# A change to a kernel

A Trainium2 kernel in raw Bass. Each change is traced through the code before it is run; then its result is given, and at the end why.

## The inputs

From the reference program:

~~~python
D_MODEL = 2048
BATCH = 1
SEQ = 256
DEPTH = 2
N_MIXERS = 2
N_META = 16
BLOCK = 128
WINDOW = 128
A_HEAD_DIM = 64
A_Q_HEADS = D_MODEL // A_HEAD_DIM
A_KV_HEADS = A_Q_HEADS // 8
A_GROUP = A_Q_HEADS // A_KV_HEADS
A_WIDTH = A_Q_HEADS * A_HEAD_DIM
A_KV_WIDTH = A_KV_HEADS * A_HEAD_DIM
A_IN = 2 * A_WIDTH + 2 * A_KV_WIDTH
B_HEAD_DIM = 128
B_HEADS = D_MODEL // B_HEAD_DIM
B_WIDTH = B_HEADS * B_HEAD_DIM
B_IN = 4 * B_WIDTH
B_PAD = BLOCK - N_META
N_BUCKETS = 32
MAX_DISTANCE = 128
N_A_LAYERS = (DEPTH + 1) // 2
N_B_LAYERS = DEPTH // 2
DEEPNORM_ALPHA = (2.0 * DEPTH) ** 0.25
DEEPNORM_BETA = (8.0 * DEPTH) ** -0.25
LN_EPS = 1e-5
NEG = -1e30
kernel_name = "hybrid_swa_sink_stickbreak_deepnorm"
_drawn_inputs = setup_inputs
def setup_inputs(seed: int = 0) -> dict:
    key = jax.random.key(seed)
    ks = jax.random.split(key, 10)
    f32 = jnp.float32
    nrm = jax.random.normal
    x = nrm(ks[0], (BATCH, SEQ, D_MODEL), f32)
    meta_tokens = nrm(ks[1], (N_META, D_MODEL), f32)
    rel_bias = 0.5 * nrm(ks[2], (N_BUCKETS, A_Q_HEADS), f32)
    w_in_a = nrm(ks[3], (N_A_LAYERS, D_MODEL, A_IN), f32) * D_MODEL ** -0.5
    sinks_a = 0.5 * nrm(ks[4], (N_A_LAYERS, A_Q_HEADS), f32)
    w_out_a = nrm(ks[5], (N_A_LAYERS, A_WIDTH, D_MODEL), f32) * (A_WIDTH ** -0.5 * DEEPNORM_BETA)
    w_in_b = nrm(ks[6], (N_B_LAYERS, D_MODEL, B_IN), f32) * D_MODEL ** -0.5
    w_out_b = nrm(ks[7], (N_B_LAYERS, B_WIDTH, D_MODEL), f32) * (B_WIDTH ** -0.5 * DEEPNORM_BETA)
    ln_g = 1.0 + 0.02 * nrm(ks[8], (DEPTH, D_MODEL), f32)
    ln_b = 0.02 * nrm(ks[9], (DEPTH, D_MODEL), f32)
    return {"x": x, "meta_tokens": meta_tokens, "rel_bias": rel_bias,
            "w_in_a": w_in_a, "sinks_a": sinks_a, "w_out_a": w_out_a,
            "w_in_b": w_in_b, "w_out_b": w_out_b, "ln_g": ln_g, "ln_b": ln_b}
def setup_inputs(seed=0):
    import zlib
    import numpy as np
    out = dict(_drawn_inputs(seed))
    spreads = {}
    factors = {'rel_bias': 3.276, 'sinks_a': 35.307}
    for name, (base, spread) in spreads.items():
        noise = np.random.default_rng([zlib.crc32(name.encode()), seed]).standard_normal(out[name].shape)
        drawn = base * np.exp(spread * noise) if base else spread * noise
        out[name] = __import__('jax').numpy.asarray(drawn.astype(out[name].dtype))
    for name, factor in factors.items():
        out[name] = (out[name] * factor).astype(out[name].dtype)
    return out
~~~

## The kernel

This version passes the check below. Parts that the changes do not touch are left out, as marked.

~~~python
import numpy as np
import concourse.bass as bass
from concourse import mybir
from contextlib import ExitStack
D = 2048
META = 16
SEQ = 256
T = META + SEQ
BLK = 128
KT = D // 128
HALF = KT // 2
CW = 256
# ... lines 13 to 18 left out
N_BUCKETS = 32
LOC = 384
TAB = LOC + T
SW = 272 + 144 + 16
# ... lines 23 to 28 stand in the diff
P_B = P_OUT_A + D // CW
B_ITERS = 8
P_OUT_B = P_B + 4 * B_ITERS
N_PAIRS = P_OUT_B + D // CW
# ... lines 33 to 38 stand in the diff
    ALU, ACT, AX = mybir.AluOpType, mybir.ActivationFunctionType, mybir.AxisListType
    with ExitStack() as ctx:
        def sb(name, shape, dt=f32):
            return ctx.enter_context(nc.sbuf_tensor(name, shape, dt))
        def sem(name):
            return ctx.enter_context(nc.semaphore(name))
        raw = sb("raw", [128, RAW_SLOTS, HALF, CW])
        w_hi = sb("w_hi", [128, SPLIT_SLOTS, HALF, CW], f32r)
        w_lo = sb("w_lo", [128, SPLIT_SLOTS, HALF, CW], f32r)
        h = sb("h", [128, KT, T])
        x_hi = sb("x_hi", [128, KT, T], f32r)
        x_lo = sb("x_lo", [128, KT, T], f32r)
# ... lines 51 to 53 left out
        ident_r = sb("ident_r", [128, 128], f32r)
        mask_r = sb("mask_r", [128, 256 + 2 * META], f32r)
# ... lines 56 to 58 left out
        ln_gb = sb("ln_gb", [128, 2, KT])
# ... lines 60 to 64 left out
        small = sb("small", [128, 7, 12])
# ... lines 66 to 68 left out
        work = sb("work", [128, WORK])
        def carve(sizes):
            at, views = 0, {}
            for name, shape in sizes:
                n = int(np.prod(shape))
                v = work[:, at:at + n]
                if len(shape) == 2:
                    v = v.rearrange("p (a b) -> p a b", b=shape[1])
                if len(shape) == 3:
                    v = v.rearrange("p (a b c) -> p a b c", b=shape[1], c=shape[2])
                views[name] = v
                at += n
            assert at <= WORK, (at, WORK)
            return views
        a = carve([("q", (2, T)), ("gate", (2, T)), ("og", (T,)), ("kT", (2, T)), ("V", (2, 256)), ("VL", (256,)),
# ... lines 84 to 90 stand in the diff
        b = carve([("q", (2, SEQ)), ("kT", (2, T)), ("vT", (2, T)), ("V", (2, 384)),
                   ("w", (2, B_Z)), ("sp", (2, B_Z)), ("gate", (2, SEQ)), ("og", (SEQ,))])
        f = carve([("r", (2, D)), ("gb", (2, D))])
        bank = [ctx.enter_context(nc.psum_tensor(f"bank{n}", [128, 512], f32)) for n in range(8)]
        acc = bank[0:2]
        scores = bank[2:4]
        pt_bank, tab_bank, o_a = bank[4:6], bank[6], bank[7]
# ... lines 98 to 110 stand in the diff
        tab_psum, tab_ready, tab_stored, bias_loaded = (sem("tab_psum"), sem("tab_ready"), sem("tab_stored"),
                                                        sem("bias_loaded"))
        sink_ready, q_hi_ready, q_lo_ready = sem("sink_ready"), sem("q_hi_ready"), sem("q_lo_ready")
# ... lines 114 to 118 left out
        gate_exp, o_read, og_hi_ready, og_lo_ready = (sem("gate_exp"), sem("o_read"), sem("og_hi_ready"),
# ... lines 120 to 122 left out
        ln_step, normed, h_offset = sem("ln_step"), sem("normed"), sem("h_offset")
        prepared_rows, mu_copied, rows_centred = sem("prepared_rows"), sem("mu_copied"), sem("rows_centred")
# ... lines 125 to 128 left out
        ht_ready, r_ready, rows_loaded = sem("ht_ready"), sem("r_ready"), sem("rows_loaded")
        summed, fin_step, out_ready, stored = sem("summed"), sem("fin_step"), sem("out_ready"), sem("stored")
        centred, last_full, last_rows = sem("centred"), sem("last_full"), sem("last_rows")
# ... lines 132 to 151 stand in the diff
                    sp.wait_ge(out_ready, 4 * j + c + 1)
                    sp.dma_start(out[j * 128:(j + 1) * 128, c * 512:(c + 1) * 512],
                                 f["r"][:, j, c * 512:(c + 1) * 512]).then_inc(stored, 16)
            sp.wait_ge(stored, 16 * 8)
# ... lines 156 to 184 stand in the diff
                            o = acc[u][:, 0:CW]
# ... lines 186 to 192 stand in the diff
                            last = mm(o, l, r, start=(kt == 0 and n == 0), stop=(kt == KT - 1 and n == 2))
                        if half == 0 and (u, k) == order[-1]:
                            last.then_inc(half_used, 1)
                        if kt == KT - 1:
                            last.then_inc(tile_full[u], 1)
# ... lines 198 to 210 stand in the diff
                for u in range(2):
                    turn_value_a(u)
            def turn_value_a(u):
                pe.wait_ge(tile_free[u], P_V + 1)
                vT = a["gate"][:, u, :]
# ... lines 216 to 222 stand in the diff
                    pe.wait_ge(q_lo_ready, i + 1)
                if u or not (isinstance(i, int) and i == 0):
                    pe.wait_ge(scores_read, 2 * (4 * i + 2 * u))
                for rows, (lo, n), q_cut in ((128, (0, 272), slice(0, 128)), (128, (272, 144), slice(128, 256)),
                                             (16, (416, 16), slice(256, 272))):
                    for step, (q, k) in enumerate(((q_hi, k_hi_cur), (q_hi, k_lo_cur), (q_lo, k_hi_cur))):
                        for h2 in range(2):
                            part = slice(64 * h2, 64 * h2 + 64)
                            m = mm(scores[h2][0:rows, lo:lo + n], q[part, u, q_cut], k[part, 0:n],
                                   start=(step == 0), stop=(step == 2))
                            if rows == 16 and step == 2:
                                m.then_inc(scores_ready, 1)
            def turn_a(i, pair):
                n = 2 * i + pair
                for b in range(2):
# ... lines 238 to 240 left out
                    if b == 0 and not (isinstance(n, int) and n == 0):
                        pe.wait_ge(pt_copied, 2 * n)
# ... lines 243 to 248 stand in the diff
            def value_a(i, pair):
                n = 2 * i + pair
# ... lines 251 to 255 left out
                for step in range(3):
                    for b in range(2):
                        cols = slice(64 * b, 64 * b + 64)
                        x, o = a["pt"][:, b, :], o_a[cols, 0:T]
                        n, l, r = ((T, a["V_cur"][:, 0, cols], x[:, 0:PT_K1]),
                                   (144, a["V_cur"][:, 1, cols], x[:, PT_K1:PT_K2]),
                                   (16, a["VL_cur"][:, cols], x[:, PT_K2:SW]))[step]
# ... lines 263 to 269 stand in the diff
                value_a(i - 1, 0)
                scores_of(i, 0)
# ... lines 272 to 282 left out
            project(P_OUT_A, og_hi, og_lo, ALL, x_from=(og_lo_ready, list(range(KT))), between=last_heads,
                    late=lambda: value_a(A_ITERS - 1, 1))
# ... lines 285 to 301 left out
            m.then_inc(mean_ready, 1)
            for u in range(2):
# ... lines 304 to 309 stand in the diff
                    z, q, k = z_bank[u], b["q"][:, u, :], b["kT"][:, u, :]
                    if u == 0:
                        pe.wait_ge(pt_copied, PT_A + 2 * i)
                    mm(z[:, 0:B_K1], k[:, 0:128], q, start=True, stop=False)
                    mm(z[:, B_K1:B_K2], k[:, 128:256], q[:, B_Q1:SEQ], start=False, stop=False)
                    mm(z[:, B_K2:B_Z], k[:, T - 128:T], q[:, B_Q2:SEQ], start=False, stop=False)
                    mm(z[:, 0:B_Q1], ident_r[:], mask_r[:, 0:B_Q1], start=False, stop=False)
                    mm(z[:, B_K1:B_Z], ident_r[:], mask_r[:, 128:128 + B_Z - B_K1], start=False, stop=True) \
                        .then_inc(z_ready, 1)
            def tails(i):
                add = dict(start=False, stop=True, skip_group_check=True)
# ... lines 321 to 348 left out
            def queries_and_keys_0():
                for half in range(2):
                    for k in range(HALF):
                        kt = half * HALF + k
                        for pair in range(2):
# ... lines 354 to 365 stand in the diff
                                o = banks[u][:, 0:cols.stop - cols.start]
# ... lines 367 to 369 left out
                                last = mm(o, wlo, xh, start=False, stop=(kt == KT - 1))
# ... lines 371 to 374 left out
            def body_b(i):
                P = P_B + 4 * i
                if isinstance(i, int):
                    queries_and_keys_0()
# ... lines 379 to 385 stand in the diff
                project(P + 3, x_hi, x_lo, SEQ_COLS, between=mid)
                attend_b(i)
            body_b(0)
# ... lines 389 to 395 stand in the diff
                    j, tg = n // 4, n % 4
# ... lines 397 to 409 left out
            for u in range(2):
# ... lines 411 to 417 stand in the diff
                        for n, (m, w) in enumerate(terms):
                            last = mm(last_acc[u][P % 2][:, 0:CW], m[:, kt, part], w[:, slot, k, :],
# ... lines 420 to 442 stand in the diff
                A(x_hi[:, cut, :], h[:, cut, :], ACT.Copy).then_inc(x_hi_ready, 1)
            def guess_rstd(y, v, ready, at, done):
                act.wait_ge(ready, at)
# ... lines 446 to 479 stand in the diff
                  pt_bank[u][:, 0:256].rearrange("p (a b) -> p a b", b=128), ACT.Copy).then_inc(v_copied, 1)
                A(a["VL"][0:16, u * 128:(u + 1) * 128], pt_bank[u][0:16, 256:384], ACT.Copy).then_inc(v_copied, 1)
            split_hi(3, 1)
            def queries(P, i):
                if not (isinstance(i, int) and i == 0):
                    act.wait_ge(q_lo_ready, i)
                for u in range(2):
                    evac(P, u, backwards(a["q"][:, u, :]), slice(0, T), A_SCALE)
            def queries_hi(i):
                act.wait_ge(tile_free[1], P_Q0 + 1 if isinstance(i, int) and i == 0 else P_Q0 + 2 * i)
                A(q_hi, a["q"], ACT.Copy).then_inc(q_hi_ready, 1)
            queries(P_Q0, 0)
# ... lines 492 to 502 stand in the diff
                        A(t, t, ACT.Exp, bias=neg_max[0:rows, col:col + 1],
                          accum_out=row_sum[0:rows, col:col + 1]).then_inc(probs_exp, 1)
                A(sink_exp, sink_shift, ACT.Exp).then_inc(probs_exp, 1)
# ... lines 506 to 512 left out
            def gate_tanh(P, i):
                for u in range(2):
                    act.wait_ge(tile_full[u], P + 1)
                    if not (isinstance(i, int) and i == 0):
                        act.wait_ge(o_read, 2 * i)
                    A(a["gate"][:, u, :], acc[u][:, 0:T], ACT.Tanh, scale=0.5).then_inc(gate_exp, 1)
            def gated_hi(i, pair):
# ... lines 520 to 526 stand in the diff
                Pg = P_Q0 + 2 * i
# ... lines 528 to 572 left out
            for u in range(2):
                square(KT - 2, u, tile_free[u], P_B)
# ... lines 575 to 595 stand in the diff
                    split_hi(P + 2, 1)
# ... lines 597 to 599 left out
                    A(b["kT"][:, u, :], k_acc[u][:, 0:T], ACT.Copy).then_inc(tile_free[u], 1)
# ... lines 601 to 617 left out
                for u in range(2):
                    act.wait_ge(sp_ready, 2 * i + u + 1)
                    A(sp_hi[:, u, :], b["sp"][:, u, :], ACT.Copy).then_inc(sp_hi_ready, 1)
# ... lines 621 to 634 stand in the diff
                split_hi(P + 5, 1)
                for u in range(2):
                    act.wait_ge(o_read, O_A + 2 * i + u + 1)
# ... lines 638 to 655 left out
        def _(dve):
# ... lines 657 to 664 stand in the diff
                cut = slice(*X_PARTS[n])
                dve.wait_ge(x_hi_ready, n + 1)
                V.tensor_tensor(x_lo[:, cut, :], h[:, cut, :], x_hi[:, cut, :].bitcast(f32), ALU.subtract) \
                 .then_inc(x_lo_ready, 1)
# ... lines 669 to 695 stand in the diff
            V.tensor_tensor(setup["tab"][0:32, 0:LOC], tab_bank[0:32, 0:LOC], setup["mask"][0:32, 0:LOC],
                            ALU.add).then_inc(tab_ready, 1)
            V.tensor_tensor(setup["tab"][0:32, LOC:TAB], o_a[0:32, 0:T], setup["mask"][0:32, LOC:TAB],
                            ALU.add).then_inc(tab_ready, 1)
            V.tensor_scalar(neg_sink, setup["sink"], -1.0, None, ALU.mult).then_inc(sink_ready, 1)
# ... lines 701 to 708 stand in the diff
            dve.wait_ge(consts_ready, 4)
# ... lines 710 to 832 left out
            V.tensor_tensor(ln["pair"], h[:, 0, :], h[:, 1, :], ALU.add).then_inc(pair_sum, 1)
# ... lines 834 to 856 left out
            V.tensor_tensor(ln["mu2"], ln["mu"], ln["mu"], ALU.mult).then_inc(ln_step, 1)
            dve.wait_ge(ln_step, 3)
# ... lines 859 to 903 stand in the diff
                for n, (z, w, s) in enumerate(parts):
                    dve.wait_ge(sp_ln, 2 * i + n + 1)
                    V.scalar_tensor_tensor(s, z, 0.0, w, ALU.max, ALU.add).then_inc(sp_ready, 1)
                for u in range(2):
# ... lines 908 to 916 stand in the diff
                split_lo(P + 4, 1)
# ... lines 918 to 920 left out
                    V.tensor_scalar(b["gate"][:, u, :], b["gate"][:, u, :], 1.0, None, ALU.add) \
# ... lines 922 to 925 left out
                    V.tensor_tensor(b["gate"][:, u, :], acc[u][:, 0:SEQ], b["gate"][:, u, :], ALU.mult) \
# ... lines 927 to 994 left out
            token_newton(1)
# ... lines 996 to 1001 stand in the diff
            pool.dma_start(setup["consts"], consts[:, 0:6, :]).then_inc(setup_loaded, 16)
            pool.dma_start(setup["sink"], sinks.to_broadcast([128, A_ITERS * 12])).then_inc(setup_loaded, 16)
# ... lines 1004 to 1016 left out
                pool.tensor_copy(k_hi_cur, a["kT"][:, ax, :]).then_inc(k_staged, 1)
# ... lines 1018 to 1029 left out
                pool.tensor_tensor(k_lo_cur, a["kT"][:, ax, :], k_hi_cur.bitcast(f32), ALU.subtract) \
# ... lines 1031 to 1038 left out
                pool.tensor_copy(a["V_cur"], V4[:, :, ax, :]).then_inc(v_staged, 1)
                pool.tensor_copy(a["VL_cur"][0:16, :], VL4[0:16, ax, :]).then_inc(v_staged, 1)
# ... lines 1041 to 1049 stand in the diff
def both(ap, apart):
    (p, n), (step, count) = ap.ap
    return bass.AP(ap.tensor, ap.offset, [[p, n], [apart, 2], [step, count]])
def half_slot(P):
    if isinstance(P, int):
        return P % 2
    return P.guaranteed_mod_val % 2
def ln_gb_at(ln_gb, n, t):
    return ln_gb[:, n, t:t + 1] if isinstance(t, int) else ln_gb[:, n, bass.ds(t, 1)]
# ... lines 1059 to 1062 left out
def kernel(**inputs):
# ... lines 1064 to 1068 left out
    rel = np.asarray(inputs["rel_bias"])
# ... lines 1070 to 1078 left out
    cols = [w_a[:, 2048:2304], w_a[:, 2304:2560], qa[:, 0:CW], qa[:, CW:2 * CW]]
# ... lines 1080 to 1082 left out
            cols.append(qa[:, (i + 2) * CW:(i + 3) * CW])
    cols += [w_oa[feats][:, i * CW:(i + 1) * CW] for i in range(8)]
# ... lines 1085 to 1092 stand in the diff
    tab_mask = np.zeros((32, TAB), np.float32)
    tab_mask[:, :LOC] = np.where((d_loc >= 0) & (d_loc < BLK), 0.0, NEG)[None, :]
# ... lines 1095 to 1099 left out
    arrays = {
# ... lines 1101 to 1103 left out
        "sinks": np.concatenate([np.tile(sinks[heads[4 * i:4 * i + 4]], 3) for i in range(8)])[None, :],
# ... lines 1105 to 1113 left out
    table = nc.dram_tensor("bias_table", (32, TAB), f32, kind="Internal")
# ... lines 1115 to 1119 left out
~~~

## The check

Each version is built for the chip and then run in the instruction-level simulator with its race detector on. The run must end, and the outputs must be finite and agree with the reference within bounds. A version can fail by a data race, a semaphore race, a deadlock, NaN or inf, wrong values, a read of memory that it has not written, or a refusal by the build. The simulator fills memory that was never written with NaN and refuses most reads of bytes that still belong to an earlier tile. The race detector takes semaphore waits and drains, with what follows from them, as order. Queue order serves between TensorE's matmuls and transposes, except in the row-tile case below; on another engine it does not order a compute instruction's write after an earlier compute instruction's read, whatever the distance. It also counts as data races, when nothing orders them, two engines on one PSUM bank and 32-partition quadrant, reads included; two matmuls from different row tiles of one tiling mode into one bank and quadrant; and two Pool instructions in which different Q7 cores both read or both write the same 16 partitions, the cores being counted from each operand's start partition. A wait on an engine's compute instruction covers its earlier compute instructions. Most reads of SBUF or PSUM bytes last written under another tensor's name are refused, padding included.

## Change 1, to the kernel above

~~~diff
--- before.py
+++ after.py
@@ -23,6 +23,8 @@
 PT_M, PT_K1, PT_T, PT_K2 = 256, 272, 400, 416
 B_K1, B_K2, B_Z = 256, 400, 416
 B_Q1, B_Q2 = BLK - META, SEQ - META
+SPINS = 38
+LN_SINGLE = 3
 P_K, P_V, P_Q0 = 0, 1, 2
 A_ITERS = 8
 P_OUT_A = P_Q0 + 2 * A_ITERS
@@ -33,6 +35,7 @@
 N_CHUNKS = 2 * N_PAIRS
 RAW_SLOTS = 2
 SPLIT_SLOTS = 4
+SPINS_0 = 15
 WORK = 2 * 2 * D
 def trunk(nc, xT, chunks, rel_bias, sinks, onehot, tab_mask, consts, ln_cols, ln_rows, table, out):
     f32, f32r = mybir.dt.float32, mybir.dt.float32r
@@ -84,7 +87,7 @@
                    ("V_cur", (2, 128)), ("VL_cur", (128,)), ("bias", (4, SW)), ("t", (4, SW)),
                    ("pt", (2, SW)), ("neg_sink", (A_ITERS * 12,))])
         neg_sink = a["neg_sink"]
-        setup = carve([("skip", (4000,)), ("onehot", (TAB,)), ("mask", (TAB,)), ("rel", (N_BUCKETS,)),
+        setup = carve([("skip", (2 * HALF * CW,)), ("onehot", (TAB,)), ("mask", (TAB,)), ("rel", (N_BUCKETS,)),
                        ("consts", (6, 128)), ("tab", (TAB,)), ("sink", (A_ITERS * 12,))])
         ln = carve([("skip", (3400,)), ("shift", (T,)), ("pair", (T,)), ("c_sum", (T,)), ("sq_sum", (T,)),
                     ("sq", (2, T)), ("mu", (T,)), ("mu2", (T,)), ("rstd", (T,)), ("var", (T,))])
@@ -98,13 +101,16 @@
         z_bank, o_b = bank[2:4], bank[5:7]
         last_acc = (bank[2:4], bank[4:6])
         k_acc_0 = bank[5:7]
+        v_acc = bank[2:4]
+        v_acc_0 = (bank[4], bank[7])
+        spin_bank = bank[7]
         raw_loaded = [sem(f"raw_loaded{s}") for s in range(RAW_SLOTS)]
         hi_ready, lo_ready, half_used = sem("hi_ready"), sem("lo_ready"), sem("half_used")
         tile_full = [sem("tile_full0"), sem("tile_full1")]
         tile_free = [sem("tile_free0"), sem("tile_free1")]
         x_loaded = [sem(f"x_loaded{n}") for n in range(5)]
-        first_loaded = [sem(f"first_loaded{n}") for n in range(6)]
-        first_hi, first_lo = sem("first_hi"), sem("first_lo")
+        kv_loaded = [sem(f"kv_loaded{n}") for n in range(9)]
+        kv_hi, kv_lo = sem("kv_hi"), sem("kv_lo")
         consts_loaded, setup_loaded, consts_ready = sem("consts_loaded"), sem("setup_loaded"), sem("consts_ready")
         banks_cleared = sem("banks_cleared")
         x_hi_ready, x_lo_ready = sem("x_hi_ready"), sem("x_lo_ready")
@@ -132,20 +138,45 @@
         PT_A, PV_A, O_A = 2 * 2 * A_ITERS, 4 * A_ITERS, 2 * A_ITERS
         block = ctx.enter_context(nc.Block())
         X_PARTS = ((0, 2), (2, 4), (4, 8), (8, 12), (12, 16))
-        X_A = len(X_PARTS)
-        W_PARTS = ((0, 0, 2), (0, 2, 4), (0, 4, 6), (0, 6, 8), (1, 0, 4), (1, 4, 8))
+        X_A, X_EARLY = len(X_PARTS), 2
+        KV_PARTS = ((0, 1), (1, 2), (2, 4), (4, 6), (6, 8))
+        KV_1_PARTS = ((2, 0, 4), (2, 4, 8), (3, 0, 4), (3, 4, 8))
+        kv_raw = raw.rearrange("p s k c -> p (s k c)").rearrange("p (k s c) -> p k s c", s=2, c=CW)
+        kv_1_raw = [None, None] + [work[:, n * HALF * CW:(n + 1) * HALF * CW].rearrange("p (k c) -> p k c", c=CW)
+                                   for n in range(2)]
+        KV_ORDER = [[0, 1], [2], [3, 4], [5], [6, 7, 8]]
+        def kv_views(n):
+            if n < len(KV_PARTS):
+                lo, hi = KV_PARTS[n]
+                r = kv_raw[:, lo:hi, :, :]
+                h, l = (w[:, 0:2, lo:hi, :].rearrange("p s k c -> p k s c") for w in (w_hi, w_lo))
+                return r, h, l
+            chunk, lo, hi = KV_1_PARTS[n - len(KV_PARTS)]
+            return kv_1_raw[chunk][:, lo:hi, :], w_hi[:, chunk, lo:hi, :], w_lo[:, chunk, lo:hi, :]
         @block.sync
         def _(sp):
             def load(n, slot):
                 sp.dma_start(raw[:, slot, :, :].rearrange("p t c -> p (t c)"), chunks[n]) \
                   .then_inc(raw_loaded[slot], 16)
-            for n, (chunk, lo, hi) in enumerate(W_PARTS):
-                loaded = first_loaded[n] if hi < HALF else raw_loaded[chunk]
-                sp.dma_start(raw[:, chunk, lo:hi, :].rearrange("p t c -> p (t c)"),
-                             chunks[chunk][:, lo * CW:hi * CW]).then_inc(loaded, 16)
-            with sp.Fori(1, N_CHUNKS // RAW_SLOTS) as r:
+            for n, cut in enumerate(X_PARTS):
+                if n >= X_EARLY:
+                    sp.dma_start(h[:, slice(*cut), :], xT[:, slice(*cut), :]).then_inc(x_loaded[n], 16)
+                for m in KV_ORDER[n]:
+                    if m < len(KV_PARTS):
+                        lo, hi = KV_PARTS[m]
+                        src = chunks[lo // 4][:, (lo % 4) * 2 * CW:(lo % 4 + hi - lo) * 2 * CW]
+                        dst = kv_raw[:, lo:hi, :, :].rearrange("p k s c -> p (k s c)")
+                    else:
+                        chunk, lo, hi = KV_1_PARTS[m - len(KV_PARTS)]
+                        src, dst = chunks[chunk][:, lo * CW:hi * CW], \
+                            kv_1_raw[chunk][:, lo:hi, :].rearrange("p k c -> p (k c)")
+                    sp.dma_start(dst, src).then_inc(kv_loaded[m], 16)
+            for s in range(RAW_SLOTS):
+                sp.wait_ge(kv_lo, (3, 5)[s])
+                load(2 * RAW_SLOTS + s, s)
+            with sp.Fori(3, N_CHUNKS // RAW_SLOTS) as r:
                 for s in range(RAW_SLOTS):
-                    sp.wait_ge(lo_ready, RAW_SLOTS * (r - 1) + s + 1)
+                    sp.wait_ge(lo_ready, RAW_SLOTS * (r - 1) + s - 3)
                     load(RAW_SLOTS * r + s, s)
             for j in range(2):
                 for c in range(4):
@@ -156,29 +187,20 @@
         @block.tensor
         def _(pe):
             mm = nc.tensor.matmul
-            def project(P, m_hi, m_lo, cols, x_from=None, between=None, token_major=False, k_outer=False,
-                        late=None):
+            def project(P, m_hi, m_lo, cols, x_from=None, between=None, token_major=False, late=None,
+                        banks=None, free_at=None):
                 for half in range(2):
-                    first_pair = isinstance(P, int) and P == 0
-                    if not first_pair:
-                        pe.wait_ge(lo_ready, 2 * P + half + 1)
+                    pe.wait_ge(lo_ready, 2 * P + half - 3)
                     slot = 2 * half_slot(P) + half
                     order = [(u, k) for u in range(2) for k in range(HALF)]
-                    if k_outer and half == 0:
-                        order.sort(key=lambda uk: uk[1])
                     for u, k in order:
                         kt = half * HALF + k
                         if late and (half, u, k) == (1, 0, 4):
                             late()
-                        if kt == 0 and not (isinstance(P, int) and P == 0):
-                            pe.wait_ge(tile_free[u], P)
+                        if kt == 0 and not banks:
+                            pe.wait_ge(tile_free[u], P if free_at is None else free_at)
                         if x_from and u == 0 and kt in x_from[1]:
                             pe.wait_ge(x_from[0], x_from[1].index(kt) + 1)
-                        if first_pair and u == 0:
-                            for n, (chunk, lo, hi) in enumerate(W_PARTS):
-                                if (chunk, lo) == (half, k):
-                                    pe.wait_ge(*((lo_ready, chunk + 1) if hi == HALF
-                                                 else (first_lo, n + 1 - chunk)))
                         whi, wlo = w_hi[:, slot, k, :], w_lo[:, slot, k, :]
                         part = slice(u * 128, u * 128 + 128)
                         if token_major:
@@ -186,7 +208,7 @@
                             terms = ((m_hi[:, kt, part], whi), (m_lo[:, kt, part], whi),
                                      (m_hi[:, kt, part], wlo))
                         else:
-                            o = acc[u][:, 0:cols.stop - cols.start]
+                            o = (banks or acc)[u][:, 0:cols.stop - cols.start]
                             terms = ((whi[:, part], m_hi[:, kt, cols]), (whi[:, part], m_lo[:, kt, cols]),
                                      (wlo[:, part], m_hi[:, kt, cols]))
                         for n, (l, r) in enumerate(terms):
@@ -198,13 +220,50 @@
                     if half == 0 and between:
                         between()
             ALL, SEQ_COLS = slice(0, T), slice(META, T)
-            project(P_K, x_hi, x_lo, ALL, x_from=(x_lo_ready, [lo for lo, _ in X_PARTS]), k_outer=True)
-            pe.wait_ge(setup_loaded, 16 * 5)
-            mm(tab_bank[0:32, 0:LOC], setup["rel"][0:32, :], setup["onehot"][0:32, 0:LOC],
-               start=True, stop=True)
-            mm(o_a[0:32, 0:T], setup["rel"][0:32, :], setup["onehot"][0:32, LOC:TAB],
-               start=True, stop=True).then_inc(tab_psum, 1)
-            project(P_V, x_hi, x_lo, ALL)
+            zeros = small.rearrange("p a b -> p (a b)")
+            pe.wait_ge(sink_ready, 1)
+            for _ in range(SPINS_0):
+                mm(o_a[0:84, 0:84], zeros, zeros, start=True, stop=True)
+            def first_terms(chunk, u, k):
+                kt = k + HALF * (chunk // 2)
+                o = (acc, v_acc)[chunk % 2][u][:, 0:T]
+                whi, wlo = (w[:, chunk, k, u * 128:u * 128 + 128] for w in (w_hi, w_lo))
+                mm(o, whi, x_hi[:, kt, :], start=(kt == 0), stop=False)
+                mm(o, whi, x_lo[:, kt, :], start=False, stop=False)
+                return mm(o, wlo, x_hi[:, kt, :], start=False, stop=(kt == KT - 1))
+            def x_arrived(kt):
+                if kt in [lo for lo, _ in X_PARTS]:
+                    pe.wait_ge(x_lo_ready, [lo for lo, _ in X_PARTS].index(kt) + 1)
+            for k in range(HALF):
+                x_arrived(k)
+                if k in [lo for lo, _ in KV_PARTS]:
+                    pe.wait_ge(kv_lo, [lo for lo, _ in KV_PARTS].index(k) + 1)
+                for chunk in range(2):
+                    for u in range(2):
+                        last = first_terms(chunk, u, k)
+            last.then_inc(half_used, 1)
+            for k in range(HALF):
+                x_arrived(HALF + k)
+                if k % 4 == 0:
+                    pe.wait_ge(kv_lo, len(KV_PARTS) + 1 + k // 4)
+                for u in range(2):
+                    last = first_terms(2, u, k)
+                    if k == HALF - 1:
+                        last.then_inc(tile_full[u], 1)
+            for u in range(2):
+                for k in range(HALF):
+                    if u == 0 and k % 4 == 0:
+                        pe.wait_ge(kv_lo, len(KV_PARTS) + 3 + k // 4)
+                    last = first_terms(3, u, k)
+                    if (u, k) == (0, 0):
+                        last.then_inc(half_used, 1)
+                last.then_inc(tile_full[u], 1)
+            def table():
+                pe.wait_ge(setup_loaded, 16 * 5)
+                mm(tab_bank[0:32, 0:LOC], setup["rel"][0:32, :], setup["onehot"][0:32, 0:LOC],
+                   start=True, stop=True)
+                mm(o_a[0:32, 0:T], setup["rel"][0:32, :], setup["onehot"][0:32, LOC:TAB],
+                   start=True, stop=True).then_inc(tab_psum, 1)
             def values_a():
                 pe.wait_ge(banks_cleared, 2)
                 pe.wait_ge(consts_loaded, 16 * 3)
@@ -216,7 +275,7 @@
                 nc.tensor.transpose(pt_bank[u][:, 0:128], vT[:, 0:128], ident[:])
                 nc.tensor.transpose(pt_bank[u][:, 128:256], vT[:, 128:256], ident[:])
                 nc.tensor.transpose(pt_bank[u][0:16, 256:384], vT[:, 256:272], ident[:]).then_inc(vt_ready, 1)
-            project(P_Q0, x_hi, x_lo, ALL, between=values_a)
+            project(P_Q0, x_hi, x_lo, ALL, between=values_a, late=table, free_at=P_K + 1)
             def scores_of(i, u):
                 if u == 0:
                     pe.wait_ge(k_staged, 2 * (i + 1))
@@ -243,6 +302,8 @@
                     nc.tensor.transpose(x[:, 0:128], t[:, 0:128], ident[:])
                     nc.tensor.transpose(x[:, 128:PT_M], t[:, 272:400], ident[:])
                     nc.tensor.transpose(x[:, PT_K1:PT_T], t[:, 128:256], ident[:])
+                for b in range(2):
+                    x, t = pt_bank[b], a["t"][:, 2 * pair + b, :]
                     mm(x[0:16, PT_M:PT_K1], t[:, 416:432], ident[:, 0:16], start=True, stop=True)
                     mm(x[0:16, PT_T:PT_K2], t[:, 400:416], ident[:, 0:16], start=True, stop=True)
                     mm(x[0:16, PT_K2:SW], t[:, 256:272], ident[:, 0:16], start=True, stop=True).then_inc(pt_ready, 1)
@@ -263,7 +324,8 @@
                         m = mm(o[:, 0:n], l, r, start=(step == 0), stop=(step == 2))
                         if step == 2:
                             m.then_inc(pv_done, 1)
-            project(P_Q0 + 1, x_hi, x_lo, ALL, between=lambda: [scores_of(0, u) for u in range(2)])
+            project(P_Q0 + 1, x_hi, x_lo, ALL, between=lambda: scores_of(0, 0),
+                    late=lambda: scores_of(0, 1))
             def body_a(i, last):
                 Pg = P_Q0 + 2 * i
                 project(Pg, x_hi, x_lo, ALL, between=lambda: turn_a(i - 1, 0))
@@ -304,6 +366,10 @@
                 pe.wait_ge(sq_ready, KT - 1 + u)
                 m = mm(bank[3][:, 0:T], mean_w[:], ln["sq"][:, u, :], start=False, stop=(u == 1))
             m.then_inc(mean_ready, 1)
+            pe.wait_ge(consts_ready, 4)
+            pe.wait_ge(o_read, O_A)
+            for _ in range(SPINS):
+                mm(spin_bank[:, 0:256], ident_r[:], mask_r[:, 0:256], start=True, stop=True)
             def scores_b(i):
                 for u in range(2):
                     pe.wait_ge(tile_free[u], P_B + 4 * i + 2)
@@ -354,12 +420,14 @@
                             P = P_B + pair
                             slot = 2 * half_slot(P) + half
                             if k == 0:
-                                pe.wait_ge(lo_ready, 2 * P + half + 1)
+                                pe.wait_ge(lo_ready, 2 * P + half - 3)
                             if kt == 0:
                                 for u in range(2):
                                     pe.wait_ge(*((tile_free[u], P_B), (pt_copied, PT_A))[pair])
-                            if pair == 0:
+                            if pair == 0 and kt < 2 * LN_SINGLE:
                                 pe.wait_ge(x_lo_ready, X_A + kt + 1)
+                            elif pair == 0 and kt % 2 == 0:
+                                pe.wait_ge(x_lo_ready, X_A + LN_SINGLE + kt // 2 + 1)
                             for u in range(2):
                                 whi, wlo = (w[:, slot, k, u * 128:u * 128 + 128] for w in (w_hi, w_lo))
                                 cols, banks = ((SEQ_COLS, acc), (ALL, k_acc_0))[pair]
@@ -379,7 +447,8 @@
                 else:
                     project(P, x_hi, x_lo, SEQ_COLS)
                     project(P + 1, x_hi, x_lo, ALL)
-                project(P + 2, x_hi, x_lo, ALL, between=lambda: scores_b(i))
+                project(P + 2, x_hi, x_lo, ALL, between=lambda: scores_b(i),
+                        banks=v_acc_0 if isinstance(i, int) else None)
                 def mid():
                     tails(i)
                     turn_values(i)
@@ -389,7 +458,7 @@
             with pe.Fori(1, B_ITERS) as i:
                 body_b(i)
             def residual_rows():
-                pe.wait_ge(h_offset, 1)
+                pe.wait_ge(h_offset, KT)
                 pe.wait_ge(o_read, O_A + KT)
                 pe.wait_ge(pt_copied, PT_A + 2 * B_ITERS)
                 for n in range(8):
@@ -411,7 +480,7 @@
                 for P in (N_PAIRS - 2, N_PAIRS - 1):
                     for kt in range(KT):
                         if u == 0 and kt % HALF == 0:
-                            pe.wait_ge(lo_ready, 2 * P + kt // HALF + 1)
+                            pe.wait_ge(lo_ready, 2 * P + kt // HALF - 3)
                         slot, k = 2 * half_slot(P) + kt // HALF, kt % HALF
                         part = slice(u * 128, u * 128 + 128)
                         terms = ((og_hi, w_hi), (og_lo, w_hi), (og_hi, w_lo))
@@ -420,23 +489,22 @@
                                       start=(kt == 0 and n == 0), stop=(kt == KT - 1 and n == 2))
                     last.then_inc(last_full, 1)
         def wait_slot_free(eng, P, half):
-            if isinstance(P, int) and P < 2:
-                return
             eng.wait_ge(half_used if half == 0 else tile_full[1], P - 1)
         @block.scalar
         def _(act):
             A = nc.scalar.activation
+            for n, cut in enumerate(X_PARTS[:X_EARLY]):
+                act.dma_start(h[:, slice(*cut), :], xT[:, slice(*cut), :]).then_inc(x_loaded[n], 16)
             nc.scalar.preload_act_table_set("exp_and_others")
-            for n, cut in enumerate(X_PARTS):
-                act.dma_start(h[:, slice(*cut), :], xT[:, slice(*cut), :]).then_inc(x_loaded[n], 16)
             def split_hi(P, half):
                 slot = 2 * half_slot(P) + half
-                act.wait_ge(raw_loaded[half], 16 * (P + 1))
+                act.wait_ge(raw_loaded[half], 16 * (P - 1))
                 wait_slot_free(act, P, half)
                 A(w_hi[:, slot, :, :], raw[:, half, :, :], ACT.Copy).then_inc(hi_ready, 1)
             def evac(P, u, dst, cols, scale=1.0):
                 act.wait_ge(tile_full[u], P + 1)
-                A(dst, acc[u][:, cols], ACT.Copy, scale=scale).then_inc(tile_free[u], 1)
+                src = v_acc if isinstance(P, int) and P == P_V else acc
+                A(dst, src[u][:, cols], ACT.Copy, scale=scale).then_inc(tile_free[u], 1)
             def x_part(n):
                 act.wait_ge(x_loaded[n], 16)
                 cut = slice(*X_PARTS[n])
@@ -446,34 +514,26 @@
                 A(y, v, ACT.Ln).then_inc(rs_guess, 1)
                 act.wait_ge(rs_guess, done + 1)
                 A(y, y, ACT.Exp, scale=-0.5).then_inc(rs_guess, 1)
-            def first_part_hi(n):
-                chunk, lo, hi = W_PARTS[n]
-                last = hi == HALF
-                act.wait_ge(raw_loaded[chunk] if last else first_loaded[n], 16)
-                A(w_hi[:, chunk, lo:hi, :], raw[:, chunk, lo:hi, :], ACT.Copy) \
-                    .then_inc(hi_ready if last else first_hi, 1)
-            for n in range(3):
+            def kv_part_hi(n):
+                act.wait_ge(kv_loaded[n], 16)
+                r, h_part, _ = kv_views(n)
+                A(h_part, r, ACT.Copy).then_inc(kv_hi, 1)
+            for n in range(X_A):
                 x_part(n)
-                first_part_hi(n)
-            first_part_hi(3)
-            x_part(3)
-            first_part_hi(4)
-            first_part_hi(5)
-            x_part(4)
-            split_hi(1, 0)
-            split_hi(1, 1)
+                for m in KV_ORDER[n]:
+                    kv_part_hi(m)
+            split_hi(2, 0)
+            for u in range(2):
+                evac(P_K, u, a["kT"][:, u, :], slice(0, T))
+            split_hi(2, 1)
+            for u in range(2):
+                evac(P_V, u, a["gate"][:, u, :], slice(0, T))
+            split_hi(3, 0)
             act.wait_ge(setup_loaded, 16 * 5)
             flat = setup["consts"].rearrange("p a b -> p (a b)")
             for dst, lo, n in ((ident_r, 0, 128), (mask_r, 128, 256 + 2 * META), (neg_upper_r, 512, 128),
                                (neg_ones_r, 640, 128)):
                 A(dst[:], flat[:, lo:lo + n], ACT.Copy).then_inc(consts_ready, 1)
-            for u in range(2):
-                evac(P_K, u, a["kT"][:, u, :], slice(0, T))
-            split_hi(2, 0)
-            split_hi(2, 1)
-            for u in range(2):
-                evac(P_V, u, a["gate"][:, u, :], slice(0, T))
-            split_hi(3, 0)
             for u in range(2):
                 act.wait_ge(vt_ready, u + 1)
                 A(a["V"][:, :, u * 128:(u + 1) * 128],
@@ -492,11 +552,9 @@
             queries_hi(0)
             split_hi(4, 0)
             split_hi(4, 1)
-            def exps(i, between=None):
+            def exps(i):
                 act.wait_ge(shift_step, 2 * (i + 1))
                 for c in range(4):
-                    if between and c == 1:
-                        between()
                     for s, (lo, n, rows) in enumerate(((0, 272, 128), (272, 144, 128), (416, 16, 16))):
                         col = 4 * s + c
                         t = a["t"][0:rows, c, lo:lo + n]
@@ -520,7 +578,8 @@
                 act.wait_ge(o_read, 2 * i + pair + 1)
                 A(og_hi[:, 2 * i + pair, :], a["og"], ACT.Copy).then_inc(og_hi_ready, 1)
             split_hi(5, 0)
-            exps(0, between=lambda: queries(P_Q0 + 1, 1))
+            queries(P_Q0 + 1, 1)
+            exps(0)
             queries_hi(1)
             split_hi(5, 1)
             def body_a(i, last):
@@ -575,21 +634,28 @@
             act.wait_ge(mean_ready, 2)
             A(ln["mu"], bank[2][:, 0:T], ACT.Copy).then_inc(mu_copied, 1)
             guess_rstd(ln["rstd"], ln["var"], ln_step, 4, 0)
-            def rounded(n):
-                for u in range(2):
-                    t = 2 * n + u
-                    act.wait_ge(normed, t + 1)
-                    A(x_hi[:, t, :], h[:, t, :], ACT.Identity, bias=ln_gb_at(ln_gb, 1, t)).then_inc(x_hi_ready, 1)
-            rounded(0)
-            with act.Fori(1, 3) as n:
-                rounded(n)
             split_hi(P_B + 1, 1)
-            with act.Fori(3, KT // 2) as n:
-                rounded(n)
+            for t in range(2 * LN_SINGLE):
+                act.wait_ge(normed, t + 1)
+                A(x_hi[:, t, :], h[:, t, :], ACT.Identity, bias=ln_gb[:, 1, t:t + 1]).then_inc(x_hi_ready, 1)
+            def scaled(n):
+                act.wait_ge(normed, n + LN_SINGLE + 1)
+                for t in (2 * n, 2 * n + 1):
+                    g, b = ln_gb[:, 0, t:t + 1], ln_gb[:, 1, t:t + 1]
+                    A(x_hi[:, t, :], h[:, t, :], ACT.Identity, scale=g, bias=b).then_inc(x_hi_ready, 1)
+                    A(h[:, t, :], h[:, t, :], ACT.Identity, scale=g, bias=b).then_inc(h_offset, 1)
+            for n in range(LN_SINGLE, KT // 2):
+                scaled(n)
+                if n == 5:
+                    split_hi(P_B + 2, 0)
+            for t in range(2 * LN_SINGLE):
+                act.wait_ge(x_lo_ready, X_A + t + 1)
+                A(h[:, t, :], h[:, t, :], ACT.Identity, bias=ln_gb[:, 1, t:t + 1]).then_inc(h_offset, 1)
             def body_b(i):
                 P = P_B + 4 * i
                 k_acc = k_acc_0 if isinstance(i, int) else acc
-                split_hi(P + 2, 0)
+                if not isinstance(i, int):
+                    split_hi(P + 2, 0)
                 for u in range(2):
                     evac(P, u, b["q"][:, u, :], slice(0, SEQ), B_SCALE)
                 if not isinstance(i, int):
@@ -621,14 +687,18 @@
                 if isinstance(i, int):
                     split_hi(P + 3, 1)
                     split_hi(P + 4, 0)
-                split_hi(P + 4, 1)
-                split_hi(P + 5, 0)
+                else:
+                    split_hi(P + 4, 1)
+                    split_hi(P + 5, 0)
                 for n, (z, w) in enumerate(parts):
                     act.wait_ge(tail_ready, 2 * i + n + 1)
                     A(w, z, ACT.Exp).then_inc(pt_copied, 1)
                 for u in range(2):
                     act.wait_ge(vtb_ready, 2 * i + u + 1)
                     A(b["V"][:, u, :], o_b[u][:, 0:384], ACT.Copy).then_inc(vb_copied, 1)
+                if isinstance(i, int):
+                    split_hi(P + 4, 1)
+                    split_hi(P + 5, 0)
                 for u in range(2):
                     act.wait_ge(tile_full[u], P + 3 + 1)
                     A(b["gate"][:, u, :], acc[u][:, 0:SEQ], ACT.Exp, scale=-1.0).then_inc(gateb_exp, 1)
@@ -657,8 +727,8 @@
             V = nc.vector
             def split_lo(P, half):
                 slot = 2 * half_slot(P) + half
-                dve.wait_ge(raw_loaded[half], 16 * (P + 1))
-                dve.wait_ge(hi_ready, 2 * P + half + 1)
+                dve.wait_ge(raw_loaded[half], 16 * (P - 1))
+                dve.wait_ge(hi_ready, 2 * P + half - 3)
                 V.tensor_tensor(w_lo[:, slot, :, :], raw[:, half, :, :], w_hi[:, slot, :, :].bitcast(f32),
                                 ALU.subtract).then_inc(lo_ready, 1)
             def x_rest(n):
@@ -669,27 +739,18 @@
             V.memset(small[:], 0.0).then_inc(sink_ready, 1)
             for n in range(2):
                 V.memset(pt_bank[n][:, PT_M:SW], 0.0).then_inc(banks_cleared, 1)
+            def kv_part_lo(n):
+                dve.wait_ge(kv_loaded[n], 16)
+                dve.wait_ge(kv_hi, n + 1)
+                r, h_part, l_part = kv_views(n)
+                V.tensor_tensor(l_part, r, h_part.bitcast(f32), ALU.subtract).then_inc(kv_lo, 1)
+            for n in range(X_A):
+                x_rest(n)
+                for m in KV_ORDER[n]:
+                    kv_part_lo(m)
+            dve.wait_ge(kv_lo, 9)
             V.memset(a["VL_cur"], 0.0).then_inc(banks_cleared, 1)
-            def first_part_lo(n):
-                chunk, lo, hi = W_PARTS[n]
-                if hi == HALF:
-                    dve.wait_ge(raw_loaded[chunk], 16)
-                    dve.wait_ge(hi_ready, chunk + 1)
-                else:
-                    dve.wait_ge(first_loaded[n], 16)
-                    dve.wait_ge(first_hi, n + 1 - chunk)
-                V.tensor_tensor(w_lo[:, chunk, lo:hi, :], raw[:, chunk, lo:hi, :],
-                                w_hi[:, chunk, lo:hi, :].bitcast(f32), ALU.subtract) \
-                 .then_inc(lo_ready if hi == HALF else first_lo, 1)
-            for n in range(3):
-                x_rest(n)
-                first_part_lo(n)
-            first_part_lo(3)
-            x_rest(3)
-            first_part_lo(4)
-            first_part_lo(5)
-            x_rest(4)
-            for P, half in ((1, 0), (1, 1)):
+            for P, half in ((2, 0), (2, 1), (3, 0)):
                 split_lo(P, half)
             dve.wait_ge(setup_loaded, 16 * 5)
             dve.wait_ge(tab_psum, 1)
@@ -701,8 +762,7 @@
             def queries_lo(i):
                 dve.wait_ge(q_hi_ready, i + 1)
                 V.tensor_tensor(q_lo, a["q"], q_hi.bitcast(f32), ALU.subtract).then_inc(q_lo_ready, 1)
-            for P, half in ((2, 0), (2, 1), (3, 0), (3, 1)):
-                split_lo(P, half)
+            split_lo(3, 1)
             queries_lo(0)
             split_lo(4, 0)
             dve.wait_ge(sink_ready, 2)
@@ -859,45 +919,67 @@
             dve.wait_ge(mean_ready, 3)
             V.scalar_tensor_tensor(ln["var"], bank[3][:, 0:T], EPS, ln["mu2"], ALU.add, ALU.subtract) \
              .then_inc(ln_step, 1)
-            mu2 = ln["mu"].rearrange("p (a t) -> p a t", a=1).to_broadcast([128, 2, T])
+            def on_pair(row):
+                return row.rearrange("p (a t) -> p a t", a=1).to_broadcast([128, 2, T])
             def centre(n):
-                hh = h[:, bass.ds(2 * n, 2), :]
-                V.tensor_tensor(hh, hh, mu2, ALU.subtract).then_inc(rows_centred, 1)
+                hh = h[:, 2 * n:2 * n + 2, :]
+                V.tensor_tensor(hh, hh, on_pair(ln["mu"]), ALU.subtract).then_inc(rows_centred, 1)
+            def single(n):
+                dve.wait_ge(rows_centred, n + 1)
+                for t in (2 * n, 2 * n + 1):
+                    V.scalar_tensor_tensor(h[:, t, :], h[:, t, :], ln_gb[:, 0, t:t + 1], ln["rstd"],
+                                           ALU.mult, ALU.mult).then_inc(normed, 1)
+                for t in (2 * n, 2 * n + 1):
+                    dve.wait_ge(x_hi_ready, X_A + t + 1)
+                    V.scalar_tensor_tensor(x_lo[:, t, :], h[:, t, :], ln_gb[:, 1, t:t + 1],
+                                           x_hi[:, t, :].bitcast(f32), ALU.add, ALU.subtract).then_inc(x_lo_ready, 1)
             def scale_rows(n):
+                hh = h[:, 2 * n:2 * n + 2, :]
                 dve.wait_ge(rows_centred, n + 1)
-                for u in range(2):
-                    t = 2 * n + u
-                    V.scalar_tensor_tensor(h[:, t, :], h[:, t, :], ln_gb_at(ln_gb, 0, t), ln["rstd"],
-                                           ALU.mult, ALU.mult).then_inc(normed, 1)
+                V.tensor_tensor(hh, hh, on_pair(ln["rstd"]), ALU.mult).then_inc(normed, 1)
             def rest(n):
-                for u in range(2):
-                    t = 2 * n + u
-                    dve.wait_ge(x_hi_ready, X_A + t + 1)
-                    V.scalar_tensor_tensor(x_lo[:, t, :], h[:, t, :], ln_gb_at(ln_gb, 1, t),
-                                           x_hi[:, t, :].bitcast(f32), ALU.add, ALU.subtract) \
-                     .then_inc(x_lo_ready, 1)
+                two = slice(2 * n, 2 * n + 2)
+                dve.wait_ge(x_hi_ready, X_A + 2 * n + 2)
+                dve.wait_ge(h_offset, 2 * (n + 1 - LN_SINGLE))
+                V.tensor_tensor(x_lo[:, two, :], h[:, two, :], x_hi[:, two, :].bitcast(f32), ALU.subtract) \
+                 .then_inc(x_lo_ready, 1)
+            def split_lo_quarter(P, half, n):
+                slot, cut = 2 * half_slot(P) + half, slice(2 * n, 2 * n + 2)
+                dve.wait_ge(raw_loaded[half], 16 * (P - 1))
+                dve.wait_ge(hi_ready, 2 * P + half - 3)
+                op = V.tensor_tensor(w_lo[:, slot, cut, :], raw[:, half, cut, :], w_hi[:, slot, cut, :].bitcast(f32),
+                                     ALU.subtract)
+                if n == 3:
+                    op.then_inc(lo_ready, 1)
             centre(0)
             centre(1)
             dve.wait_ge(ln_step, 4)
             dve.wait_ge(rs_guess, 2)
             newton(ln["rstd"], ln["var"], ln["mu2"], ln_step, 4)
-            scale_rows(0)
-            rest(0)
-            with dve.Fori(1, 4) as n:
-                scale_rows(n)
-                centre(n + 1)
+            single(0)
+            single(1)
+            for n in range(2, LN_SINGLE):
+                centre(n)
+                single(n)
+            centre(LN_SINGLE)
+            scale_rows(LN_SINGLE)
+            for n in range(LN_SINGLE, KT // 2):
+                if n + 1 < KT // 2:
+                    centre(n + 1)
+                    scale_rows(n + 1)
+                if n == LN_SINGLE:
+                    split_lo_quarter(P_B + 1, 1, 0)
+                    split_lo_quarter(P_B + 1, 1, 1)
                 rest(n)
-            split_lo(P_B + 1, 1)
-            with dve.Fori(4, KT // 2 - 1) as n:
-                scale_rows(n)
-                centre(n + 1)
-                rest(n)
-            scale_rows(KT // 2 - 1)
-            rest(KT // 2 - 1)
+                if n == LN_SINGLE:
+                    split_lo_quarter(P_B + 1, 1, 2)
+                    split_lo_quarter(P_B + 1, 1, 3)
+                if n == KT // 2 - 2:
+                    split_lo(P_B + 2, 0)
             def body_b(i):
                 P = P_B + 4 * i
                 ahead = ((3, 1), (4, 0))
-                for p, half in ((2, 0), (2, 1), (3, 0)) + (() if isinstance(i, int) else ahead):
+                for p, half in ((2, 1), (3, 0)) if isinstance(i, int) else ((2, 0), (2, 1), (3, 0)) + ahead:
                     split_lo(P + p, half)
                 parts = [(z_bank[u][:, 0:B_Z], b["w"][:, u, :], b["sp"][:, u, :]) for u in range(2)]
                 dve.wait_ge(pt_copied, PT_A + 2 * i)
@@ -908,9 +990,10 @@
                     dve.wait_ge(sp_hi_ready, 2 * i + u + 1)
                     V.tensor_tensor(sp_lo[:, u, :], b["sp"][:, u, :], sp_hi[:, u, :].bitcast(f32),
                                     ALU.subtract).then_inc(sp_lo_ready, 1)
+                v_acc = v_acc_0 if isinstance(i, int) else acc
                 for u in range(2):
                     dve.wait_ge(tile_full[u], P + 3)
-                    V.tensor_copy(b["vT"][:, u, :], acc[u][:, 0:T]).then_inc(tile_free[u], 1)
+                    V.tensor_copy(b["vT"][:, u, :], v_acc[u][:, 0:T]).then_inc(tile_free[u], 1)
                 if isinstance(i, int):
                     for p, half in ahead:
                         split_lo(P + p, half)
@@ -996,6 +1079,7 @@
             normalise_tokens(1, range(4))
         @block.gpsimd
         def _(pool):
+            pool.wait_ge(kv_loaded[6], 16)
             pool.dma_start(setup["rel"][0:32, :], rel_bias).then_inc(setup_loaded, 16)
             pool.dma_start(setup["onehot"][0:32, :], onehot).then_inc(setup_loaded, 16)
             pool.dma_start(setup["mask"][0:32, :], tab_mask).then_inc(setup_loaded, 16)
@@ -1041,9 +1125,6 @@
             stage(0, True)
             with pool.Fori(1, A_ITERS) as i:
                 stage(i, False)
-            pool.wait_ge(x_lo_ready, X_A + KT)
-            offset = ln_gb[:, 1, :].rearrange("p (t a) -> p t a", a=1).to_broadcast([128, KT, T])
-            pool.tensor_tensor(h[:], h[:], offset, ALU.add).then_inc(h_offset, 1)
 def backwards(ap):
     (p, n), (step, count) = ap.ap
     return bass.AP(ap.tensor, ap.offset + step * (count - 1), [[p, n], [-step, count]])
@@ -1085,8 +1166,11 @@
     for i in range(8):
         cols += [w_b[:, n * D + i * CW:n * D + (i + 1) * CW] for n in range(4)]
     cols += [w_ob[:, i * CW:(i + 1) * CW] for i in range(8)]
-    chunks = np.stack([c.reshape(2, HALF, 128, CW).transpose(0, 2, 1, 3) for c in cols]) \
-               .reshape(N_CHUNKS, 128, HALF * CW)
+    halves = [c.reshape(2, HALF, 128, CW).transpose(0, 2, 1, 3) for c in cols]
+    kv = np.stack([halves[0], halves[1]], 3)
+    halves[0:2] = [kv[0].reshape(128, 2, HALF * CW).transpose(1, 0, 2).reshape(2, 128, HALF, CW),
+                   np.stack([halves[0][1], halves[1][1]])]
+    chunks = np.stack(halves).reshape(N_CHUNKS, 128, HALF * CW)
     d_loc, d_all = 255 - np.arange(LOC), T - 1 - np.arange(T)
     dist = np.concatenate([d_loc, d_all])
     onehot = (t5_bucket(dist)[None, :] == np.arange(N_BUCKETS)[:, None]).astype(np.float32)
~~~

### Trace

1. The diff, hunk by hunk.
 - Constants SPINS, LN_SINGLE, SPINS_0; `setup` skip grows from 4000 to 2*8*256 = 4096 floats.
 - Bank aliases: `v_acc` = banks 2,3; `v_acc_0` = banks 4,7; `spin_bank` = bank 7. Semaphores `first_*` become `kv_loaded[9]`, `kv_hi`, `kv_lo`.
 - Sync: chunks 0,1 (k-interleaved) go into `raw`, chunks 2,3 into `work[0:4096]`; chunks 4,5 load after `kv_lo` 3 and 5; the loop starts at r=3.
 - PE: lo_ready targets fall by 4; spins into `o_a`; K and V projected together; table moved into `project(P_Q0)`; turn_a split in two loops; spins in bank 7; `banks` argument; h_offset target KT.
 - ACT: x loads, kv parts, reordered splits and evacuations, LN scaling, h offset.
 - DVE: kv parts, `VL_cur` memset moved, LN rewritten, quarter splits, `v_acc` for vT.
 - Pool: wait on `kv_loaded[6]`; h offset removed. Host: halves repacked.

2. Host layout. halves[c] has shape (2,128,8,256). kv = stack axis 3: (2,128,8,2,256). kv[0] reshaped (128,2,2048), transposed to (2,128,2048): chunk 0 holds k 0..3 with both chunks interleaved, chunk 1 k 4..7. The load for lo=2, hi=4 takes chunks[0][:, 1024:2048], which is k 2,3. For lo=4: chunks[1][:, 0:1024]; lo=6: [1024:2048]. For (1,2): chunks[0][:, 512:1024]. halves[0:2] becomes a list [array of 2 x (128,8,256), array of 2 x (128,8,256)]. `halves[0][1]` on the right is evaluated before the assignment. The second stack holds K's half 1 and V's half 1. So flat chunks are 2 = K half 1 and 3 = V half 1.

3. Split slots. In `first_terms`, chunk 0: K half 0 at w_hi slot 0; chunk 1: V half 0 at slot 1; chunk 2 K half 1; chunk 3 V half 1. kt = k + 8*(chunk//2); chunk%2 picks K or V. This agrees. `kv_views` for n<5: w[:,0:2,lo:hi,:] permuted to p k s c, matching kv_raw[:, lo:hi] with s the chunk.

4. raw reuse. kv_raw k occupies 512 floats, so raw slot 0 (floats 0..2047) holds k 0..3, parts 0,1,2. `sp.wait_ge(kv_lo, 3)` covers the DVE reads of parts 0..2; ACT's reads precede through kv_hi. Slot 1 waits 5. raw_loaded[s] first reaches 16 for chunk 4+s, P=2: 16*(P-1)=16. Loop r=3: lo_ready >= 2*2+s-3 = 1+s; split_lo(2,0) gives 1, split_lo(2,1) gives 2. Good. hi_ready target for (2,0): 1. r=4: 3+s, agreeing.

5. Split slot reuse. wait_slot_free(P=2, half 0): half_used >= 1, incremented after K and V half 0, all of chunks 0 and 1. Slot 0 is free. (2,1): slot 1, tile_full[1] >= 1: after chunk 2, later than chunk 1. Good. (3,0): slot 2, half_used >= 2, incremented by the last matmul of chunk 3's first `first_terms`, after all of chunk 2. (3,1): slot 3, tile_full[1] >= 2: after chunk 3. (4,0): half_used >= 3 is from project(P_Q0) half 0, P=2. Numbering is intact. DVE writes w_lo after hi_ready, so transitively ordered.

6. ACT order. Is `split_hi(3, 1)` after the V evacuations deadlock-free? split_hi(2,0) awaits load chunk 4, which awaits kv_lo 3. evac(P_K) waits tile_full 1. split_hi(3,0) needs chunk 6, needing lo_ready 1. Then setup_loaded 80; Pool waits kv_loaded[6] only. DVE splits (2,0),(2,1),(3,0), then waits setup_loaded and tab_psum. tab_psum arises in `table`, called in project(P_Q0) at half 1, u 0, k 4; PE needs lo_ready 2*2+1-3=2 and, between, values_a: banks_cleared 2, consts_loaded, tile_free >= 2. These come from ACT's evac(P_V), after split_hi(3,0), or rather before it. banks_cleared 2 comes from the DVE memsets. DVE reaches tab_psum without needing PE beyond. PE reaches `table` needing lo_ready 2, given. No cycle.

7. Do the banks clash? K in acc banks 0,1; V in banks 2,3. project(P_Q0) writes acc with free_at = 1: tile_free[u] >= 1 is evac(P_K). PE's values_a writes pt_bank 4,5. The DVE memsets of banks 4,5 precede through banks_cleared. scores_of(0,0) writes banks 2,3, whose V evacuation by ACT ended: values_a waits tile_free >= 2. Ordered. Spins write `o_a` = bank 7, partitions 0..83; table writes it later in PE order. Row tiles: full K=128 and then K=32; are spins on `zeros` [128,84] f32, initialised by memset with sink_ready 1. Then the table matmul in bank 7 uses rows 0..31, a different tiling; "two matmuls from different row tiles of one tiling mode" does not cover a full tile against a 32-row one. 7*12=84 fits.

8. Later sink_ready thresholds: DVE memset increments once as before; no count change.

9. Work aliasing. kv_1_raw occupies work[0:4096]; setup tensors begin at 4096. Size: 4096+656+656+32+768+656+96 = 6960 < 8192. Where is `a` in those bytes? Lengths: q 544, gate 544, og 272, kT 544, V 512, VL 256: 2672; V_cur 256, VL_cur 128 plus unseen lines. evac(P_K) writes a["kT"] at 1360..1904, inside kv_1_raw chunk 2 [0:2048]. Who has read those? ACT's reads are earlier on ACT, but DVE's kv_part_lo(5),(6) read them: kv_lo 7. evac waits tile_full[0] >= 1, which PE reached after kv_lo >= 5+1+1 = 7. Closed. evac(P_V) writes gate 544..1088: same chunk. ACT's own reads complete before kv_hi. Writes of a["V"] at 1904..2416 touch chunk 3 region: vt_ready follows kv_lo >= 9. VL likewise.

10. The bias and `t` buffers, neg_sink at the end: neg_sink position is after t and pt. Does it overlap setup? Carved extents: bias 4*432=1728, t 1728, pt 864, neg_sink 96. Unseen sizes lie between, so whether bias ends below 4096 cannot be totalled; formerly setup started at 4000, and now 4096, which only moves setup upward. Its new top is 6960 against 6864. Is anything of `a` written while setup is read? The layout after VL_cur (3056) with unseen pieces: k_hi_cur etc. may be separate. If bias starts at 3056, it ends 4784, overlapping setup in either version (from 4096 now, from 4000 before); the guards of those loads are unprinted. neg_sink would be at 3056+1728+1728+864 = 7376..7472, above 6960. At that total neg_sink lies above setup. queries write at 0..544. Table store occurs before the bias load through the DRAM table, which needs tab_ready. onehot and mask are read by then. But setup["consts"] at 5440..6208 overlaps t (4784..6512): t is written following consts_ready? DVE has `dve.wait_ge(consts_ready, 4)`. setup tab at 6208..6864, sink to 6960: pt at 6512..7376 is written after transposes, long after the table store read. Closed.

11. `VL_cur` memset: at 2928..3056, in chunk 3's raw. It follows `dve.wait_ge(kv_lo, 9)`, and kv_lo carries kv_hi 9, so ACT's reads are ordered too. Pool's staging writes to V_cur and VL_cur await V data. k staging waits tile_free presumably. The VL memset previously gave banks_cleared 3; still 3.

12. Pool's setup loads land above 4096, no raw there. `wait_ge(kv_loaded[6],16)` is a single increment.

13. x_lo_ready in first part: PE k=0,2,4 wait index+1 = 1,2,3; 8,12 give 4,5. ACT and DVE order: x_part(n) then KV_ORDER[n]; DVE the same. x loads of parts 0,1 issue from ACT.

14. turn_a reorder. The transposes of b=0 and b=1 precede the mm with 16 columns. Is the wait for each b in hidden lines 238-240? They sit in the first loop before the transposes, so both precede. `m.then_inc(pt_ready)` still once per b. mm writes with start clear bank bits only. K for t[:,416:432] is all 128 partitions, though only 16 written by probabilities; as before.

15. scores_of(0,1) is now in `late`, half 1 of P_Q0+1, u 0, k 4. ACT does split_hi(5,0), queries(P_Q0+1,1), exps(0). queries(3, 1) waits q_lo_ready 1 and tile_full 4, then writes a["q"]; PE reads q_hi, staged. q_hi then written by queries_hi(1) waiting tile_free[1] >= 4? `P_Q0 + 2*i` = 4: tile_free[1] 4 is its own queries evacuation, which follows tile_full[1] 4, thus scores_of(0,1). Closed. Deadlock: project(3) half 1 needs lo_ready 2*3+1-3=4: split_lo(3,1), before queries_lo(0). The late call waits scores_read for nothing at i=0,u=1? `if u or ...: scores_read >= 2*(0+2)/...` gives 4*0+2*1=2, times 2 = 4. DVE must read four score pieces of u=0, which need split_lo(4,0) first: hi(4,0) needs half_used >= 3, and P=4 load needs lo_ready 3. Fine. Bias needed for the score reads: table store and bias load, which need nothing of PE after `table`. ACT split_hi(4,1) waits tile_full[1] >= 3, done. ACT split_hi(5,0) waits half_used >= 4, from project(3) half 0, before scores. Does DVE have split_lo(4,1) or (5,0) before reading u=0 scores? Both are met without `late`. split_lo(5,1) would need tile_full[1] 4; ACT emits it after exps, so DVE cannot sensibly hold it earlier, as exps needs shift_step.

16. LN. ACT split_hi(P_B+1,1) moves before rounding; its slot: P_B=26, P+1=27, tile_full[1] >= 26, done by earlier projection. split_hi(P_B+2,0) at n==5: P=28, half_used >= 27. Is half_used 27 reached? half_used counts 1 for K/V half 0, 2 at chunk 3, then one per P: after P=26 half 0 it is 27. In queries_and_keys_0, half 0 processes kt 0..7 for both pairs. kt=6 needs x_lo_ready X_A+3+3+1 = X_A+7.

17. x_lo_ready counts: singles give 6 for tiles 0..5; pair n=3 gives the 7th: matches. Last kt=14: X_A+3+7+1=X_A+11; total 6+5=11. For kt<8 PE needs n=3 only. ACT at n=5 has done scaled(3..5); scaled(5) waits normed 5+4=9. normed: 6 singles, then n=3→7, 4→8, 5→9. Good.

18. DVE: `rest(3)` waits x_hi X_A+8, h_offset 2. scale_rows(4) earlier. split_lo_quarter(27,1,...): hi_ready 2*27+1-3=52, ACT's before. At n=6 (KT//2-2) after rest(6): split_lo(28,0), hi issued after scaled(5); needs half_used 27, PE half 0 needs lo_ready for (27,0)=51 and rest(3): no DVE step ahead. PE half 1 pair 1 needs 52. Fine. But do scaled(6), needed by rest(6), sit behind split_hi(28,0)? Yes, and that needs only half 0: closes.

19. h_offset: scaled gives 10, trailing singles 6: 16=KT. In `scaled`, x_hi reads h, then h is overwritten in place by ACT: WAR on ACT itself, with no wait! "on another engine it does not order a write after an earlier read, whatever the distance." `A(x_hi[:, t, :], h[:, t, :], ...)` reads h[t]; next `A(h[:, t, :], h[:, t, :], ...)` writes h[t] with only the wait normed before. Nothing between waits for x_hi_ready. The check states queue order does not serve.

20. Does anything order it transitively? The h write is the next ACT instruction at t=6; ACT waits only normed before the pair. No drain is printed. The trailing loop by contrast waits x_lo_ready, after x_hi_ready. Thus t=6 has an unordered write after read, on every schedule.

21. Earlier similar places are considered: guess_rstd's `A(y, y, Exp)` waits rs_guess. The DVE quarter splits write distinct cuts. The exponentials' in-place t is a single instruction. In kv evacuation, evac(P_K) writes kT over work after ACT's own read of kv_1_raw, ordered through kv_hi, DVE and PE. Nothing certain precedes step 19 in the start phase.

22. DVE `single`: x_lo reads h[t] and ACT later rewrites after x_lo_ready; ordered. vT with v_acc_0: bank 7 after spins, same PE; bank 4 previous pt readers hidden but pt_copied PT_A waited. These close.

23. Forecast: the kernel runs through layer A and meets the same-engine write after read on h[:, 6, :] in `scaled`; a data race is the likely first failure.

Verdict before the run: it fails with a data race (chance of passing: 10 in 100).

### Result

The version passed the check. It also gave the right result on a Trainium2 chip.

## Why change 1 passed

A near version failed with a data race:

~~~text
RaceCondition: Single-core race (core 0)
WRITE(work) without proper synchronization with prior op WRITE(work) which is DVE instruction #4, but this WRITE is only synchronized with DVE instructions through #0. The current op is SDMA packets on HWDGE queue of SP (qSPDynamicHW) engines 0,1,2,3,4,5,6,7,8,9,10,11,12,13,14,15 (#10 on engine 0).
Prior Instruction I-4599 : DVE Memset out=[dt.float32@work_set+2928:[[8192, 128], [1, 128]]] mode=Const constant=0  update:S[banks_cleared]++1
[cut]
~~~

From that version to this one:

~~~diff
--- before.py
+++ after.py
@@ -740,5 +740,4 @@
             for n in range(2):
                 V.memset(pt_bank[n][:, PT_M:SW], 0.0).then_inc(banks_cleared, 1)
-            V.memset(a["VL_cur"], 0.0).then_inc(banks_cleared, 1)
             def kv_part_lo(n):
                 dve.wait_ge(kv_loaded[n], 16)
@@ -750,4 +749,6 @@
                 for m in KV_ORDER[n]:
                     kv_part_lo(m)
+            dve.wait_ge(kv_lo, 9)
+            V.memset(a["VL_cur"], 0.0).then_inc(banks_cleared, 1)
             for P, half in ((2, 0), (2, 1), (3, 0)):
                 split_lo(P, half)
~~~

The easiest place to break is `V.memset(a["VL_cur"], 0.0)`. `kv_1_raw` stages raw weight chunks 2 and 3 in floats 0 to 4095 of `work`. The sizes in `a` put `VL_cur` at 2928 to 3055, inside the part of chunk 3 that `(3, 0, 4)` loads into floats 2048 to 3071.

In the near version the memset followed the two bank memsets. The message names it at `work_set+2928` against an SP-queue DMA write to `work`. It says that this DMA is synchronised with DVE only through #0. The DMA is likely the load of `(3, 0, 4)`, the one whose floats contain 2928. Those loads wait for nothing from DVE, so zeros and weights could land in either order.

The passing version puts `dve.wait_ge(kv_lo, 9)` and then the memset after the loop. Nine increments mean that every `kv_part_lo` has finished. Each one waited on its `kv_loaded[n]`, so the loads have landed, and on `kv_hi`, so ACT has read the bytes. The wait also orders the memset after DVE's own reads of them. By the check's stated rule, queue order would not do that. Without the wait but in the new place: not run.

That two unordered writes race comes from the check's rules and the message; the overlap comes from the code.

The trace in hindsight. Steps 19 and 20 went wrong. They took `A(x_hi[:, t, :], h[:, t, :], ...)` followed by `A(h[:, t, :], h[:, t, :], ...)` as a certain data race. That follows the check's sentence about queue order word for word, but the run reported nothing. The sentence did not settle whether this pair is reported, and no message says why. The PSUM page calls the ScalarE queue strict FIFO, yet that speaks of queues and does not by itself settle a write after a read. The trace called the race certain without any message for such a pair.

Step 10 says sizes between `VL_cur` and `neg_sink` are unseen. They are printed: `bias` 3056 to 4784, `t` to 6512, `pt` to 7376, `neg_sink` to 7472.

Step 15 leaves one closure to "cannot sensibly hold it", which is a guess, not a line.

Step 11 did place `VL_cur` at 2928 to 3056 in the raw bytes of chunk 3 and closed it with the right wait.

To carry over. When a load is moved into a shared work buffer, compute which carved views its floats cover, and check that each early memset of those views waits for the load and for every reader of the loaded bytes.
